# A change to a kernel

A Trainium2 kernel in raw Bass. Each change is traced through the code before it is run; then its result is given, and at the end why.

## The inputs

From the reference program:

~~~python
D_MODEL = 1024
BATCH = 1
SEQ = 1024
DEPTH = 1
MIX_DIM = D_MODEL
RWKV_HEADS = 8
RWKV_HEAD_DIM = 64
RWKV_DIM = RWKV_HEADS * RWKV_HEAD_DIM
LORA_W = 64
LORA_A = 64
LORA_G = 128
DIFF_HEADS = 4
DIFF_HEAD_DIM = 64
DIFF_DIM = DIFF_HEADS * 2 * DIFF_HEAD_DIM
RWKV_COLS = 3 * RWKV_DIM + LORA_W + LORA_A + LORA_G
DIFF_COLS = 3 * DIFF_DIM
IN_COLS = RWKV_COLS + DIFF_COLS
Q_BLOCK = 128
D_FF = 2816
CONV_WIDTH = 3
DECAY_SCALE = math.exp(-0.5)
RWKV_LN_EPS = 64e-5
NORM_EPS = 1e-6
SUBLN_EPS = 1e-5
NEG_INF = -1e30
CHUNK = 64
HEAD_DIM = 64
H_FOX = 8
H_CHK = 8
W_FOX = H_FOX * HEAD_DIM
W_CHK = H_CHK * HEAD_DIM
LEFT_CHUNKS = 8
MAX_REL = 128
N_REL = 2 * MAX_REL + 1
N_BRANCH = 2
D_FF_2 = 4 * D_MODEL
EPS = 1e-6
NEG = -1e30
N_IN = 3 * W_FOX + H_FOX + 3 * W_CHK + N_BRANCH * D_MODEL
SPLITS = tuple(np.cumsum([W_FOX, W_FOX, W_FOX, H_FOX, W_CHK, W_CHK, W_CHK]).tolist())
_drawn_inputs = setup_inputs
def setup_inputs(seed=0):
    out = dict(first_inputs(seed))
    for name, value in second_inputs(seed + 1).items():
        if name != "x":
            out[name + "_2"] = value
    return out
def setup_inputs(seed=0):
    import zlib
    import numpy as np
    out = dict(_drawn_inputs(seed))
    spreads = {}
    factors = {'k_k': 8.0,
     'ln_x_b': 5.452,
     'lambda_q1': 8.0,
     'conv_b': 3.24,
     'norm1_2': 8.0,
     'rel_bias_2': 3.632,
     'norm2_2': 4.076,
     'final_norm_2': 2.673}
    for name, (base, spread) in spreads.items():
        noise = np.random.default_rng([zlib.crc32(name.encode()), seed]).standard_normal(out[name].shape)
        drawn = base * np.exp(spread * noise) if base else spread * noise
        out[name] = __import__('jax').numpy.asarray(drawn.astype(out[name].dtype))
    for name, factor in factors.items():
        out[name] = (out[name] * factor).astype(out[name].dtype)
    return out
~~~

## The kernel

This version passes the check below. Parts that the changes do not touch are left out, as marked.

~~~python
import math
from contextlib import ExitStack
import numpy as np
import concourse.bass as bass
from concourse import mybir
F32 = mybir.dt.float32
F32R = mybir.dt.float32r
ALU = mybir.AluOpType
ACT = mybir.ActivationFunctionType
AX_X = mybir.AxisListType.X
P = 128
T = 1024
D = 1024
KT = D // P
TT = T // P
HALF = 512
RWKV_TILES = 4
# ... lines 18 to 21 left out
FF_TILES = D_FF // P
FF2_TILES = 4096 // P
IN_TILES = 26
SHIFTED_TILES = 14
WA_TILE, G_TILE = 12, 13
# ... lines 27 to 36 left out
N_REL = 2 * P + 1
REL = BAND + P - 1
# ... lines 39 to 63 left out
CHUNK = 64
class Steps:
    def __init__(self, sem, names):
        self.sem, self.names, self.at = sem, names, 0
        self.index = {name: k for k, name in enumerate(names)}
        assert len(self.index) == len(names)
    def start(self, eng):
        eng.sem_inc(self.sem, len(self.names))
    def done(self, instruction, name):
        assert self.names[self.at % len(self.names)] == name, (name, self.names[self.at % len(self.names)])
        self.at += 1
        instruction.then_inc(self.sem, 1)
    def wait(self, eng, name, j):
        eng.wait_ge(self.sem, j * len(self.names) + (len(self.names) + self.index[name] + 1))
    def wait_last(self, eng, names, j):
        if names:
            self.wait(eng, max(names, key=self.index.get), j)
    def wait_iterations(self, eng, j):
        eng.wait_ge(self.sem, j * len(self.names) + len(self.names))
def build_program(nc, a, out):
    ctx = ExitStack()
    with ctx:
        base = 16512
        KB = 1024
        def at(name, offset_kb, shape, dt=F32):
            return nc.alloc_sbuf_tensor_at(name, shape, dt, offset=base + int(offset_kb * KB))
        def sem(name):
            return ctx.enter_context(nc.semaphore(name))
# ... lines 92 to 101 left out
        headones = at("headones", 206.25, [P, P])
        small = at("small", 206.75, [P, 64])
        rstd = at("rstd", 144, [P, T])
# ... lines 105 to 107 left out
        y = at("y", 112, [P, KT, T])
# ... lines 109 to 115 stand in the diff
        cneg = at("cneg", 178, [FOX_HEADS, T])
# ... lines 117 to 136 left out
        ps = ctx.enter_context(nc.psum_tensor("ps", [P, 8, HALF], F32))
        def bank2(slot):
            return ps[:, 2 * slot:2 * slot + 2, :]
        residual = dram("residual", (KT, P, T))
        proj1 = dram("proj1", (IN_TILES, P, T))
# ... lines 142 to 150 left out
        wa = at("wa", 88, [P, T])
        gl = at("gl", 92, [P, T])
        chunk_mask = at("chunk_mask", 96, [P, T])
        lora_w = at("lora_w", 100, [P, P])
# ... lines 155 to 158 left out
        ar = at("ar", 104, [P, TT, 2, P])
        bh_t = at("bh_t", 128, [P, TT, P])
# ... lines 161 to 166 stand in the diff
        dec = at("dec", 168, [P, T])
        dec_inv = at("dec_inv", 172, [P, T])
        kk = at("kk", 176, [P, T])
        kb = at("kb", 180, [P, T])
# ... lines 171 to 186 left out
        bonus = at("bonus", 200, [P, TT, 2])
# ... lines 188 to 190 left out
        rk_heads = at("rk_heads", 205.125, [P, RWKV_TILES, 2])
# ... lines 192 to 194 left out
        kh1 = at("kh1", 104, [P, 2, T], F32R)
# ... lines 196 to 212 stand in the diff
        ls = at("ls", 128, [P, 2, T], F32R)
# ... lines 214 to 237 left out
        src_stored = [sem(f"src_stored{s}") for s in range(2)]
# ... lines 239 to 249 left out
        evac_done = sem("evac_done")
# ... lines 251 to 257 stand in the diff
        def col_at(name, i):
# ... lines 259 to 261 left out
        def load_w(sp, n, s, source, first=False):
# ... lines 263 to 265 left out
        def split_hi(act, n, s, first=False):
            act.wait_ge(w_loaded[s], 8 * (n - s) + 16)
            if not first:
                act.wait_ge(mm_done, n - 1)
            nc.scalar.activation(wh[:, s, :, :], wraw[:, s, :, :], ACT.Copy).then_inc(w_hi, 1)
        def split_lo(pool, n, s, first=False):
# ... lines 272 to 339 left out
        def stat_reciprocal(dve, k):
# ... lines 341 to 349 stand in the diff
        gate_w_ready = sem("gate_w_ready")
        masks = sem("masks")
        lora_act = sem("lora_act")
        rk_heads_ready = sem("rk_heads_ready")
        NBLK = TT
        SQUARINGS = 5
# ... lines 356 to 364 stand in the diff
        sc_act = Steps(sem("sc_act"), ["tA0", "tA1"])
        sc_dve = Steps(sem("sc_dve"), ["SB00", "SB01", "SB10", "SB11", "SN0", "SN1"])
        rw_pe = Steps(sem("rw_pe"), ["M00", "N00", "M01", "N01", "tV0", "tV1", "N10", "N11", "bonus", "M10", "M11", "W10", "W11",
# ... lines 368 to 372 left out
        rw_act = Steps(sem("rw_act"), ["m00", "n00", "m01", "n01", "tV0", "tV1", "n10", "n11", "bonus", "m10", "m11",
                                       "n20", "n21", "m20", "m21", "n30", "n31", "m30", "m31", "n40", "n41",
                                       "AV0", "AV1", "tB0", "tB1", "tK0", "tK1", "X00", "X10", "X01", "X11"] +
                       [f"S{c}" for c in range(15)])
        rw_dve = Steps(sem("rw_dve"), ["U10", "V11", "U11", "U20", "V21", "U21", "U30", "V31", "U31", "SK00", "SK01",
                                       "U40", "V41", "U41", "SK10", "SK11", "U50", "U51", "Phi0", "Phi1", "G0", "G1",
                                       "Y0", "Y1"])
        rw_pool = Steps(sem("rw_pool"), ["I0", "I1", "pcI", "bv"])
        out_pe = Steps(sem("out_pe"), ["tY0", "tY1", "gate0", "gate1"])
        out_act = Steps(sem("out_act"), ["square", "root", "ln0", "ln1", "hi"])
        out_dve = Steps(sem("out_dve"), ["sum", "mean", "center", "var", "rr", "norm", "gate0", "gate1"])
        out_pool = Steps(sem("out_pool"), ["lo"])
# ... lines 385 to 418 stand in the diff
# ... lines 419 to 423 left out
        def scores_pe(pe, j, first=False):
# ... lines 425 to 491 left out
        def turn_pe(pe, j, name, of):
            h = int(name[-1])
            bank = 3 if name[1] == "V" else 2
            for i in range(4):
                b = 4 * h + i
                ins = nc.tensor.transpose(ps[:, bank + 4 * h, i * P:(i + 1) * P], of[:, b * P:(b + 1) * P], ident[:, :])
            rw_pe.done(ins, name)
# ... lines 499 to 532 left out
        def local_outputs_pe(pe, j, b):
# ... lines 534 to 540 left out
            if b == NBLK - 1:
                rw_pe.done(ins, "YL")
# ... lines 543 to 556 stand in the diff
# ... lines 557 to 583 left out
            for hh in range(2):
# ... lines 585 to 588 left out
                rw_pe.done(ins, f"AV{hh}")
            pre_pool.wait(pe, "Bh", j)
# ... lines 591 to 597 stand in the diff
                gate_pe(pe, j - 1)
            pre_pool.wait(pe, "Kh", j)
            for h in range(2):
                rw_act.wait(pe, f"tB{h}", j)
# ... lines 602 to 666 left out
        fn_act = nc.scalar.activation
        def prepare_act(act, j, what):
            if what[:4] == "lora":
                h = int(what[-1])
# ... lines 671 to 694 stand in the diff
                sc_pe.wait(act, f"tA{g}", j)
                bank = ps[:, 1 + 4 * g, :].rearrange("p (b h c) -> p b h c", b=4, h=2)
# ... lines 697 to 703 left out
        def level_act(act, j, l, what):
            for hh in range(2):
                to = n_of(l)[:, hh, :, :] if what == "n" else mm_um[:, hh, :, 1, :]
                rw_pe.wait(act, f"{what.upper()}{l}{hh}", j)
                rw_act.done(fn_act(to, ps[:, 4 * hh + (2 if what == "n" else 1), :].rearrange("p (b c) -> p b c", b=NBLK),
                                   ACT.Copy), f"{what}{l}{hh}")
        def turned_act(act, j, k, to):
            for h in range(2):
                rw_pe.wait(act, f"t{k}{h}", j)
                if k == "V" and h == 0:
                    rw_pool.wait(act, "bv", j - 1)
                rw_act.done(fn_act(to[:, 4 * h:4 * h + 4, :], ps[:, (3 if k == "V" else 2) + 4 * h, :], ACT.Copy),
                            f"t{k}{h}")
        def square_out_act(act, j):
            out_dve.wait(act, "center", j)
# ... lines 719 to 783 left out
        def blocks(x):
            return x.rearrange("p (b t) -> p b t", b=TT)
        def chunks(x):
            return x[:, :].rearrange("p (c t) -> p c t", t=CHUNK)
# ... lines 788 to 802 stand in the diff
                part = kb[:, int(what[2]) * (T // 4):(int(what[2]) + 1) * (T // 4)]
# ... lines 804 to 810 stand in the diff
                done(tt(kb[:, :], kk[:, :], iclr[:, :], ALU.mult), "kb")
            elif what == "mixed":
                pre_dve.wait(dve, "kb", j)
# ... lines 814 to 816 left out
            elif what == "decayed":
                pre_act.wait(dve, "Pp", j)
                rw_pe.wait(dve, "SK1", j - 1)
# ... lines 820 to 826 stand in the diff
                pre_dve.wait(dve, "km", j)
                done(tt(ktl[:, :], k, dec_inv[:, :], ALU.mult), "Kt")
                rw_pool.wait(dve, "pcI", j - 1)
# ... lines 830 to 876 left out
            out_dve.done(nc.vector.tensor_reduce(y_mean[:, :, :], yb[:, :, :, :], AX_X, ALU.add), "sum")
# ... lines 878 to 888 left out
        def scale_dve(dve, j):
            out_act.wait(dve, "root", j)
            out_dve.done(nc.vector.reciprocal(y_rs[:, :, :], y_rs[:, :, :]), "rr")
            out_dve.wait(dve, "rr", j)
            out_dve.done(nc.vector.tensor_tensor(yb[:, :, :, :], yb[:, :, :, :],
                                                 y_rs[:, :, :].unsqueeze(3).broadcast_to([P, NBLK, 2, CHUNK]),
                                                 ALU.mult), "norm")
        def rwkv_dve(dve, j):
# ... lines 897 to 902 stand in the diff
# ... lines 903 to 947 left out
        def prepare_pool(pool, j):
            tt = nc.gpsimd.tensor_tensor
            ends = dec[:, CHUNK - 1:T:CHUNK].unsqueeze(2).broadcast_to([P, T // CHUNK, CHUNK])
            rw_pe.wait(pool, "tK1", j - 1)
            pre_dve.wait(pool, "Bt", j)
# ... lines 953 to 959 stand in the diff
                          "lo")
        def rwkv_pool(pool, j):
            tt = nc.gpsimd.tensor_tensor
            rw_pe.wait(pool, "YS", j - 1)
# ... lines 964 to 985 left out
# ... lines 986 to 994 stand in the diff
            ends, made = {}, sum(LEAD1)
            for b in range(HEADS1):
                for n in range(TT):
                    for g in groups1(n):
                        for u in range(made // UNIT, (made + FILL1[b][n][g]) // UNIT):
# ... lines 1000 to 1006 stand in the diff
            pe, act, dve = ["tv00", "s00", "tv01", "s01"], ["vt00", "vt01", "ex000", "ex001"], ["sl0", "mx000", "mx001"]
            for b in range(HEADS1 + 1):
# ... lines 1009 to 1021 left out
                for n in range(TT):
# ... lines 1023 to 1034 left out
                    if n >= 4:
                        dve.append(f"pt{b}{n}1")
# ... lines 1037 to 1045 stand in the diff
                    if more:
# ... lines 1047 to 1057 left out
        d1_pe, d1_act, d1_dve = (Steps(sem(name), names)
                                 for name, names in zip(("d1_pe", "d1_act", "d1_dve"), d1_names()))
        d1_loaded = sem("d1_loaded")
        hl1_hi = sem("hl1_hi")
# ... lines 1062 to 1064 left out
        parked1_stored = sem("parked1_stored")
        park1_loaded = [sem(f"park1_loaded{t}") for t in range(HEADS1)]
        def source1(n):
# ... lines 1068 to 1075 stand in the diff
        def d1_program_pe(pe):
            mm = nc.tensor.matmul
            made = [0]
            turned = [[]]
            def fill(count):
                for _ in range(count):
                    u, k = divmod(made[0], UNIT)
                    n = FIRST1 + u
                    s = n % 2
# ... lines 1085 to 1094 stand in the diff
                    made[0] += 1
            def bank_free(use):
                for steps, name in turned[0]:
                    steps.wait(pe, name, 0)
# ... lines 1099 to 1129 left out
            def turn_output(b, h):
                d1_dve.wait(pe, f"on{b}{TT - 1}", 0)
                bank_free([(d1_act, f"ot{b}{h}"), (d1_dve, f"lo{b}{h}")])
                for i in range(4):
                    ins = nc.tensor.transpose(ps[:, 4, i * P:(i + 1) * P], osb1[b % 2][:, 4 * h + i, :], ident[:, :])
                d1_pe.done(ins, f"to{b}{h}")
            def output(b, n):
                d1_act.wait(pe, f"pt{b}{n}0", 0)
                if n >= 4:
                    d1_dve.wait(pe, f"pt{b}{n}1", 0)
                d1_act.wait(pe, f"vt{b}1", 0)
                if n:
                    d1_dve.wait(pe, f"os{b}{n - 1}", 0)
                elif b:
                    d1_dve.wait(pe, f"os{b - 1}{TT - 1}", 0)
                for k in range(n + 1):
                    ins = mm(ps[:, 5, n % 4 * P:n % 4 * P + P], pt1[:, n % 2, k * P:(k + 1) * P], vt1[b % 2][:, k, :],
                             start=k == 0, stop=k == n)
                d1_pe.done(ins, f"o{b}{n}")
# ... lines 1149 to 1156 left out
            for b in range(HEADS1):
                for n in range(TT):
# ... lines 1159 to 1169 left out
                        turn_values(b + 1, 1)
# ... lines 1171 to 1180 stand in the diff
                for h in range(2):
                    d1_pe.wait(act, f"tv{b}{h}", 0)
                    if b >= 2:
                        d1_pe.wait(act, f"o{b - 2}{TT - 1}", 0)
# ... lines 1185 to 1204 left out
            def output(b, h):
                d1_pe.wait(act, f"to{b}{h}", 0)
                act.wait_ge(parked1_stored, 32 * b)
                d1_act.done(fn(ost1[:, h, :], ps[:, 4, :], ACT.Copy, scale=small[:, 4:5]), f"ot{b}{h}")
# ... lines 1209 to 1217 left out
            for b in range(HEADS1):
# ... lines 1219 to 1222 left out
                for n in range(TT):
# ... lines 1224 to 1244 left out
                    if n == TT - 1 and b + 1 < HEADS1:
                        values(b + 1)
# ... lines 1247 to 1257 stand in the diff
            def slope(b):
                if b:
                    d1_dve.wait(dve, f"mx{b - 1}{TT - 1}1", 0)
# ... lines 1261 to 1287 left out
            def output(b, n):
                d1_pe.wait(dve, f"o{b}{n}", 0)
                d1_dve.done(nc.vector.tensor_copy(osb1[b % 2][:, n, :], ps[:, 5, n % 4 * P:n % 4 * P + P]), f"os{b}{n}")
# ... lines 1291 to 1301 left out
            def evac(u):
# ... lines 1303 to 1309 stand in the diff
                    tile = ORDER1[FIRST1 + u]
                    dve.wait_ge(evac_done, FIRST1 + u + 1)
                    dve.wait_ge(shift_done, 1)
                    nc.vector.tensor_tensor(diff_t[:, :], shifted[:, 0:T], shifted[:, 1:T + 1], ALU.subtract)\
# ... lines 1314 to 1320 stand in the diff
# ... lines 1321 to 1324 left out
            for b in range(HEADS1):
# ... lines 1326 to 1330 left out
                for n in range(TT):
# ... lines 1332 to 1337 left out
                    if n >= 4:
                        d1_pe.wait(dve, f"t{b}{n}1", 0)
# ... lines 1340 to 1349 stand in the diff
# ... lines 1350 to 1354 left out
# ... lines 1355 to 1365 stand in the diff
                d1_pe.wait(sp, f"tv{b - 1}1", 0)
# ... lines 1367 to 1372 left out
            sp.dma_start(vraw1[:, :], proj1[22 + b]).then_inc(d1_loaded, 16)
        def d1_program_sp(sp):
            for b in range(HEADS1 + 1):
# ... lines 1376 to 1386 stand in the diff
                sp.dma_start(to[:, 4 + t, :].bitcast(F32), parked1[t, half]).then_inc(park1_loaded[t], 16)
            sp.wait_ge(parked1_stored, 32 * HEADS1)
            rw_pe.wait(sp, "bonus", last)
# ... lines 1390 to 1400 left out
        PAIRS, FOX_PAIRS = 8, 4
# ... lines 1402 to 1411 left out
        LEAD = [6, 6]
# ... lines 1413 to 1437 left out
        TURN_BANK = turn_banks()
# ... lines 1439 to 1477 left out
        a2_pe, a2_act, a2_dve = (Steps(sem(name), names)
                                 for name, names in zip(("a2_pe", "a2_act", "a2_dve"), a2_names()))
# ... lines 1480 to 1491 left out
        STAGES1 = 16 * 9
# ... lines 1493 to 1519 left out
            def fill(count):
                for _ in range(count):
                    u, k = divmod(made[0], UNIT)
                    n = U_GATES + u
                    s = n % 2
                    kt, part, h = k // 6, k % 6 // 2, k % 2
                    if k == 0:
                        pe.wait_ge(w_lo, n + 1)
                        pe.wait_ge(evac_done, n)
                    w = (wh, wh, wl)[part]
                    x = (xh, xl, xh)[part]
                    ins = mm(ps[:, 6 + h, :], w[:, s, kt, :], x[:, kt, h * HALF:(h + 1) * HALF],
                             start=kt == 0 and part == 0, stop=kt == KT - 1 and part == 2)
                    if k == UNIT - 1:
                        ins.then_inc(mm_done, 1)
                    made[0] += 1
# ... lines 1536 to 1640 left out
            def output(b, h):
                a2_pe.wait(act, f"o{b}{2 * h + 1}", 0)
                if b < PAIRS - 1:
                    act.wait_ge(parked_stored[h], 32 * b)
                    to = ost[:, h, :]
                else:
                    to = xh[:, b, h * HALF:(h + 1) * HALF]
                a2_act.done(fn(to, ps[:, 5, :], ACT.Copy), f"ot{b}{h}")
# ... lines 1649 to 1966 left out
        ff1_act = Steps(sem("ff1_act"), [f"{x}{t}" for t in range(2) for x in ("cg", "cv", "ge", "h")])
        ff1_dve = Steps(sem("ff1_dve"), [f"{x}{t}" for t in range(2) for x in ("ag", "bg", "av", "bv", "m", "l")])
# ... lines 1969 to 2063 left out
        def _(sp):
# ... lines 2065 to 2070 left out
            for n in range(2, FIRST1 + 3):
# ... lines 2072 to 2076 left out
                if n == FIRST1 + 1:
                    sp.wait_ge(hi1_stored[0], 16 * 3)
                    sp.wait_ge(lo1_stored[0], 16 * 3)
                    sp.wait_ge(stage_stored[0], 16)
                    d1_loads(sp, 0)
            for s in range(2):
# ... lines 2083 to 2110 stand in the diff
                if j >= 2:
# ... lines 2112 to 2208 left out
                sp.dma_start(out[t * P:(t + 1) * P, :], y[:, t, :]).then_inc(out_stored, 16)
            sp.wait_ge(out_stored, 16 * TT)
        @block.gpsimd
        def _(pool):
            for steps in (pre_pool, rw_pool, out_pool):
                steps.start(pool)
            pool.sem_inc(d_lo, 1)
            nc.gpsimd.memset(ident[:, :], 0.0).then_inc(consts, 1)
            nc.gpsimd.memset(ones[:, :], 1.0).then_inc(consts, 1)
# ... lines 2218 to 2259 left out
            for n in range(2, IN_TILES + 2):
                split_lo(pool, n, n % 2)
                c = n - 2
                if c < 8:
# ... lines 2264 to 2272 stand in the diff
            for n in range(U_OUT + 2, U_UP + 2):
# ... lines 2274 to 2313 left out
                    split_lo(pool, U_UP2 + 2 * c + k, (U_UP2 + k) % 2)
# ... lines 2315 to 2321 stand in the diff
            nc.scalar.activation(small[:, 4:5], col("diff_subln", 0), ACT.Copy, scale=1.0 - LAM_INIT)\
# ... lines 2323 to 2332 left out
            for u in range(FIRST1):
                s = u % 2
                split_hi(act, u + 2, s)
                act.wait_ge(evac_done, u + 1)
# ... lines 2337 to 2356 stand in the diff
# ... lines 2357 to 2418 left out
# ... lines 2419 to 2425 stand in the diff
# ... lines 2426 to 2441 left out
            for s in range(2):
                unit_products(pe, s, s, 0, first=True)
# ... lines 2444 to 2453 stand in the diff
            for j in range(RWKV_TILES):
# ... lines 2455 to 2511 left out
            for k in range(2):
                unit_products(pe, U_UP2 + 2 * c + k, (U_UP2 + k) % 2)
# ... lines 2514 to 2520 stand in the diff
            nc.vector.memset(shifted[:, 0:1], 0.0).then_inc(shift_done, 1)
# ... lines 2522 to 2546 left out
            for u in range(FIRST1):
                k = u % 2
# ... lines 2549 to 2565 stand in the diff
# ... lines 2566 to 2674 left out
~~~

## The check

Each version is built for the chip and then run in the instruction-level simulator with its race detector on. The run must end, and the outputs must be finite and agree with the reference within bounds. A version can fail by a data race, a semaphore race, a deadlock, NaN or inf, wrong values, a read of memory that it has not written, or a refusal by the build. The simulator fills memory that was never written with NaN and refuses most reads of bytes that still belong to an earlier tile.

## Change 1, to the kernel above

~~~diff
--- before.py
+++ after.py
@@ -109,7 +109,8 @@
         xin = at("xin", 112, [P, TT, D])
         shifted = at("shifted", 148, [P, T + 8])
         stage = at("stage", 153, [P, 2, T])
-        diff_t = at("diff_t", 161, [P, T])
+        stage1 = at("stage1", 188, [P, 2, T])
+        diff_t = at("diff_t", 196, [P, T])
         fa = at("fa", 166, [FOX_HEADS, T])
         fa_abs = at("fa_abs", 170, [FOX_HEADS, T])
         fa_ones = at("fa_ones", 174, [FOX_HEADS, T])
@@ -161,6 +162,7 @@
         kh_t = at("kh_t", 132, [P, TT, P])
         v_t = at("v_t", 136, [P, TT, P])
         rkv = at("rkv", 16, [P, 3, T])
+        rkv0 = [at("r0", 132, [P, T]), at("k0", 136, [P, T]), at("v0", 124, [P, T])]
         sg = at("sg", 156, [P, T])
         iclr = at("iclr", 160, [P, T])
         css = at("css", 164, [P, T])
@@ -196,17 +198,17 @@
         kl1 = at("kl1", 112, [P, T], F32R)
         vraw1 = at("vraw1", 116, [P, T])
         vt1 = [at("vt1_0", 120, [P, TT, P]), at("vt1_1", 124, [P, TT, P])]
-        abias = at("abias", 128, [P, T])
+        abias = at("abias", 152.25, [P, T])
         pt1 = at("pt1", 132, [P, 2, T])
-        osb1 = [at("osb1_0", 140, [P, TT, P]), at("osb1_1", 200, [P, TT, P])]
-        pbuf1 = at("pbuf1", 165, [P, 3, 2, T])
-        ost1 = at("ost1", 189, [P, 2, HALF], F32R)
-        ost1_lo = at("ost1_lo", 193, [P, 2, HALF], F32R)
-        sq_out = at("sq_out", 197, [P, P])
-        negmax1 = at("negmax1", 197.5, [P, TT, 2])
-        rowsum1 = at("rowsum1", 197.625, [P, TT, 2])
-        weight1 = at("weight1", 197.75, [P, TT])
-        osq1 = at("osq1", 197.875, [P, TT])
+        osb1 = [at("osb1_0", 156.25, [P, TT, P]), at("osb1_1", 200, [P, TT, P])]
+        pbuf1 = at("pbuf1", 161.25, [P, 3, 2, T])
+        ost1 = at("ost1", 128, [P, 2, HALF], F32R)
+        ost1_lo = at("ost1_lo", 140, [P, 2, HALF], F32R)
+        sq_out = at("sq_out", 102, [P, P])
+        negmax1 = at("negmax1", 102.5, [P, TT, 2])
+        rowsum1 = at("rowsum1", 102.625, [P, TT, 2])
+        weight1 = at("weight1", 102.75, [P, TT])
+        osq1 = at("osq1", 102.875, [P, TT])
         hs1 = at("hs1", 165, [P, 2, T], F32R)
         ls1 = at("ls1", 173, [P, 2, T], F32R)
         hs = at("hs", 120, [P, 2, T], F32R)
@@ -251,7 +253,6 @@
         shift_done = sem("shift_done")
         stage_ready = sem("stage_ready")
         stage_stored = [sem(f"stage_stored{s}") for s in range(2)]
-        phase = sem("phase")
         marks = sem("marks")
         def col(name, i, n=1):
             return cols[:, COL[name] + i:COL[name] + i + n]
@@ -341,9 +342,6 @@
             dve.wait_ge(stat_root, k + 1)
             nc.vector.reciprocal(rstd[:, :], rstd[:, :]).then_inc(rstd_ready, 1)
             dve.wait_ge(rstd_ready, k + 1)
-        def phase_end(eng, k):
-            eng.drain().then_inc(phase, 1)
-            eng.wait_ge(phase, 4 * k)
         lora_ready = sem("lora_ready")
         lora_w_ready = sem("lora_w_ready")
         rkv_ready = sem("rkv_ready")
@@ -356,9 +354,12 @@
         UNIT = 6 * KT
         MASKS = 15
         ROWS = [slice(0, CHUNK), slice(CHUNK, P)]
-        pre_pe = Steps(sem("pre_pe"), ["d0", "i0", "d1", "i1", "n0", "n1"])
-        pre_act = Steps(sem("pre_act"), ["w0", "a0", "w1", "a1", "ksq", "r0", "r1", "P", "Pi", "Pp"])
-        pre_dve = Steps(sem("pre_dve"), ["css", "cp", "clamp", "rc0", "rc1", "rc2", "rc3", "kk", "kb", "ka", "km",
+        pre_pe = Steps(sem("pre_pe"), ["d0", "i0", "d1", "i1"])
+        pre_norm = Steps(sem("pre_norm"), ["n0", "n1"])
+        pre_act = Steps(sem("pre_act"), ["w0", "a0", "w1", "a1", "P", "Pi", "Pp"])
+        pre_root = Steps(sem("pre_root"), ["ksq", "r0", "r1"])
+        pre_sum = Steps(sem("pre_sum"), ["css", "cp"])
+        pre_dve = Steps(sem("pre_dve"), ["clamp", "rc0", "rc1", "rc2", "rc3", "kk", "kb", "ka", "km",
                                          "A", "R", "Bt", "Kt", "pc"])
         pre_pool = Steps(sem("pre_pool"), ["Bh", "Kh", "z"])
         sc_pe = Steps(sem("sc_pe"), ["SB0", "SB1", "SN", "tA0", "tA1"])
@@ -385,34 +386,43 @@
         block = ctx.enter_context(nc.Block())
         def tile64(to, left, right, **kw):
             return nc.tensor.matmul(to, left, right, **kw)
-        def prepare_pe(pe, j, what, first=False):
+        def rkv_of(j, k):
+            return rkv[:, k, :] if j else rkv0[k][:, :]
+        def lora_bank(j, k):
+            return 3 + 4 * k if j else k
+        def norm_bank(j, h):
+            return 2 + 4 * h if j else 4 + h
+        def prepare_pe(pe, j, what):
             mm = nc.tensor.matmul
             if what == "lora0" or what == "lora1":
                 h = int(what[-1])
                 half = slice(h * HALF, (h + 1) * HALF)
                 if h == 0:
                     pe.wait_ge(lora_w_ready, 32 * j + 32)
-                if h == 0 and not first:
+                if h == 0 and j:
                     rw_act.wait(pe, "bonus", j - 1)
                 elif h == 1:
                     pre_act.wait(pe, "w0", j)
-                pre_pe.done(mm(ps[:, 3, :], lora_w[0:64, :], wa[0:64, half], start=True, stop=True), f"d{h}")
-                if h == 0 and not first:
+                pre_pe.done(mm(ps[:, lora_bank(j, 0), :], lora_w[0:64, :], wa[0:64, half], start=True, stop=True), f"d{h}")
+                if h == 0 and j:
                     rw_act.wait(pe, "tV1", j - 1)
                 elif h == 1:
                     pre_act.wait(pe, "a0", j)
-                pre_pe.done(mm(ps[:, 7, :], lora_w[64:128, :], wa[64:128, half], start=True, stop=True), f"i{h}")
+                pre_pe.done(mm(ps[:, lora_bank(j, 1), :], lora_w[64:128, :], wa[64:128, half], start=True, stop=True), f"i{h}")
             else:
-                pre_act.wait(pe, "ksq", j)
-                if not first:
+                pre_root.wait(pe, "ksq", j)
+                if j:
                     rw_act.wait(pe, "n41", j - 1)
                 for h in range(2):
-                    pre_pe.done(mm(ps[:, 2 + 4 * h, :], headones[:, :], kk[:, h * HALF:(h + 1) * HALF], start=True,
+                    pre_norm.done(mm(ps[:, norm_bank(j, h), :], headones[:, :], kk[:, h * HALF:(h + 1) * HALF], start=True,
                                    stop=True), f"n{h}")
         def scores_of_block(pe, j, b):
             if b == 0:
                 pre_dve.wait(pe, "Bt", j)
-                rw_dve.wait(pe, "G1", j - 1)
+                if j:
+                    rw_dve.wait(pe, "G1", j - 1)
+                else:
+                    pe.wait_ge(evac_done, IN_TILES)
             g, i = b // 4, b % 4
             for hh in range(2):
                 for r in range(2):
@@ -543,14 +553,14 @@
         def rwkv_pe(pe, j):
             last = j == RWKV_TILES - 1
             first_level_pe(pe, j)
-            turn_pe(pe, j, "tV0", rkv[:, 2, :])
-            turn_pe(pe, j, "tV1", rkv[:, 2, :])
+            turn_pe(pe, j, "tV0", rkv_of(j, 2))
+            turn_pe(pe, j, "tV1", rkv_of(j, 2))
             level_pe(pe, j, 1, "N")
             rw_act.wait(pe, "tV0", j)
             pre_pool.wait(pe, "z", j)
             pe.wait_ge(rk_heads_ready, 1)
             for b in range(NBLK):
-                ins = nc.tensor.matmul(ps[:, 3, 2 * b:2 * b + 2], rkv[:, 0, b * P:(b + 1) * P], rk_heads[:, j, :],
+                ins = nc.tensor.matmul(ps[:, 3, 2 * b:2 * b + 2], rkv_of(j, 0)[:, b * P:(b + 1) * P], rk_heads[:, j, :],
                                        start=True, stop=True)
             rw_pe.done(ins, "bonus")
             level_pe(pe, j, 1, "M")
@@ -591,7 +601,7 @@
             if last:
                 rw_act.wait(pe, "n41", j)
             else:
-                pre_act.wait(pe, "r1", j + 1)
+                pre_root.wait(pe, "r1", j + 1)
             turn_pe(pe, j, "tB0", bhc)
             turn_pe(pe, j, "tB1", bhc)
             if j:
@@ -671,24 +681,25 @@
                 half = slice(h * HALF, (h + 1) * HALF)
                 if h == 0:
                     pre_dve.wait(act, "A", j - 1)
-                for k, n, to, bank, bias_ in (("d", "w", sg, 3, "w_decay0"), ("i", "a", iclr, 7, "w_iclr0")):
+                for k, n, to, bank, bias_ in (("d", "w", sg, lora_bank(j, 0), "w_decay0"),
+                                              ("i", "a", iclr, lora_bank(j, 1), "w_iclr0")):
                     pre_pe.wait(act, f"{k}{h}", j)
                     pre_act.done(fn_act(to[:, half], ps[:, bank, :], ACT.Sigmoid, bias=col(bias_, j)), f"{n}{h}")
             elif what == "ksq":
                 act.wait_ge(rkv_ready, 48 * j + 48)
                 pre_dve.wait(act, "Bt", j - 1)
-                pre_act.done(fn_act(kk[:, :], rkv[:, 1, :], ACT.Square, scale=col("k_k", j)), "ksq")
+                pre_root.done(fn_act(kk[:, :], rkv_of(j, 1), ACT.Square, scale=col("k_k", j)), "ksq")
             elif what == "root":
                 for h in range(2):
-                    pre_pe.wait(act, f"n{h}", j)
-                    pre_act.done(fn_act(kb[:, h * HALF:(h + 1) * HALF], ps[:, 2 + 4 * h, :], ACT.Sqrt), f"r{h}")
+                    pre_norm.wait(act, f"n{h}", j)
+                    pre_root.done(fn_act(kb[:, h * HALF:(h + 1) * HALF], ps[:, norm_bank(j, h), :], ACT.Sqrt), f"r{h}")
             else:
                 pre_dve.wait(act, "pc", j - 1)
                 pre_pool.wait(act, "Kh", j - 1)
-                pre_dve.wait(act, "css", j)
+                pre_sum.wait(act, "css", j)
                 pre_act.done(fn_act(dec[:, :], css[:, :], ACT.Exp, scale=-DECAY_SCALE), "P")
                 pre_act.done(fn_act(dec_inv[:, :], css[:, :], ACT.Exp, scale=DECAY_SCALE), "Pi")
-                pre_dve.wait(act, "cp", j)
+                pre_sum.wait(act, "cp", j)
                 pre_act.done(fn_act(sg[:, :], sg[:, :], ACT.Exp, scale=-DECAY_SCALE), "Pp")
         def scores_act(act, j):
             for g in range(2):
@@ -788,15 +799,15 @@
         def prepare_dve(dve, j, what):
             tt, stt = nc.vector.tensor_tensor, nc.vector.scalar_tensor_tensor
             done = pre_dve.done
-            k = rkv[:, 1, :]
+            k = rkv_of(j, 1)
             if what == "sum":
                 pre_act.wait(dve, "w1", j)
                 pre_act.wait(dve, "Pi", j - 1)
-                done(nc.vector.tensor_tensor_scan(css[:, :], chunk_mask[:, :], sg[:, :], 0.0, ALU.mult, ALU.add), "css")
-                pre_dve.wait(dve, "css", j)
-                done(tt(sg[:, :], css[:, :], sg[:, :], ALU.subtract), "cp")
+                pre_sum.done(nc.vector.tensor_tensor_scan(css[:, :], chunk_mask[:, :], sg[:, :], 0.0, ALU.mult, ALU.add), "css")
+                pre_sum.wait(dve, "css", j)
+                pre_sum.done(tt(sg[:, :], css[:, :], sg[:, :], ALU.subtract), "cp")
             elif what == "clamp":
-                pre_act.wait(dve, "r1", j)
+                pre_root.wait(dve, "r1", j)
                 done(nc.vector.tensor_scalar(kb[:, :], kb[:, :], 1e-12, None, ALU.max), "clamp")
                 pre_dve.wait(dve, "clamp", j)
             elif what[:2] == "rc":
@@ -804,7 +815,7 @@
                 done(nc.vector.reciprocal(part, part), what)
             elif what == "keys":
                 pre_dve.wait(dve, "rc3", j)
-                pre_pe.wait(dve, "n1", j)
+                pre_norm.wait(dve, "n1", j)
                 done(stt(out=kk[:, :], in0=k, scalar=col("k_k", j), in1=kb[:, :], op0=ALU.mult, op1=ALU.mult), "kk")
                 pre_dve.wait(dve, "kk", j)
                 pre_act.wait(dve, "a1", j)
@@ -820,7 +831,7 @@
                 rw_dve.wait(dve, "G1", j - 1)
                 done(stt(out=ar[:, :, 0, :], in0=blocks(kk[:, :]), scalar=-1.0, in1=blocks(sg[:, :]), op0=ALU.mult,
                          op1=ALU.mult), "A")
-                done(tt(ar[:, :, 1, :], blocks(rkv[:, 0, :]), blocks(dec[:, :]), ALU.mult), "R")
+                done(tt(ar[:, :, 1, :], blocks(rkv_of(j, 0)), blocks(dec[:, :]), ALU.mult), "R")
                 pre_pool.wait(dve, "Kh", j - 1)
                 done(tt(bt[:, :], kb[:, :], dec_inv[:, :], ALU.mult), "Bt")
             else:
@@ -897,6 +908,10 @@
             tt = nc.vector.tensor_tensor
             last = j == RWKV_TILES - 1
             strict_scores_dve(dve, j)
+            if j == 0:
+                for s in range(2):
+                    dve.wait_ge(stage_stored[s], STAGES1)
+                prepare_dve(dve, 0, "ends")
             if j:
                 center_dve(dve, j - 1)
                 var_dve(dve, j - 1)
@@ -953,7 +968,7 @@
             pre_pool.done(tt(chunks(bhc), chunks(bt), ends, ALU.mult), "Bh")
             pre_dve.wait(pool, "Kt", j)
             pre_pool.done(tt(chunks(khc), chunks(ktl), ends, ALU.mult), "Kh")
-            pre_pool.done(tt(rkv[:, 0, :], rkv[:, 0, :], rkv[:, 1, :], ALU.mult), "z")
+            pre_pool.done(tt(rkv_of(j, 0), rkv_of(j, 0), rkv_of(j, 1), ALU.mult), "z")
         def lo_pool(pool, j):
             out_act.wait(pool, "hi", j)
             out_pool.done(nc.gpsimd.tensor_tensor(xl[:, j, :], y_mix[:, :], xh[:, j, :].bitcast(F32), ALU.subtract),
@@ -986,9 +1001,9 @@
         HEADS1, FIRST1 = DIFF_HEADS, 12
         ORDER1 = [*range(14, 26), 12, 13, 0, 4, 8, 1, 5, 9, 2, 6, 10, 3, 7, 11]
         THREE1 = [[12], [12], [12], [12], [12, 12], [12, 12], [12, 12], [12, 12]]
-        FOUR1 = [[16], [16], [16], [16], [16, 16], [16, 32], [12, 12], [12, 12]]
-        LEAD1, TAIL1 = [12, 12], [24]
-        FILL1 = [[[6], [6], [6], [6], *THREE1[4:]], FOUR1, FOUR1, [*THREE1[:6], [6, 6], [6, 6]]]
+        MIDDLE1 = [[9], [9], [9], [9], *THREE1[4:]]
+        LEAD1, TAIL1 = [12, 12], [24, 12, 12, 12, 12, 24, 48]
+        FILL1 = [[[6], [6], [6], [6], *THREE1[4:]], MIDDLE1, MIDDLE1, [*THREE1[:6], [6, 6], [6, 6]]]
         def groups1(n):
             return range(n // 4 + 1)
         def unit_ends1():
@@ -1000,7 +1015,7 @@
                             ends.setdefault((b, n), []).append(u)
                         made += FILL1[b][n][g]
             assert made + sum(TAIL1) == 14 * UNIT, made
-            ends[HEADS1, 0] = [13]
+            ends[HEADS1, 0] = [11, 12, 13]
             return ends
         ENDS1 = unit_ends1()
         def d1_names():
@@ -1037,9 +1052,10 @@
                     if n in (2, 3) and b:
                         pe.append(f"to{b - 1}{n - 2}")
                         act.append(f"ot{b - 1}{n - 2}")
-                        dve.append(f"lo{b - 1}{n - 2}")
                     if n:
                         dve.append(f"os{b}{n - 1}")
+                    if n in (2, 3) and b:
+                        dve.append(f"lo{b - 1}{n - 2}")
                     if n + 1 < TT:
                         act.append(f"sc{b}{n + 1}")
                         dve.append(f"pb{b}{n + 1}")
@@ -1068,8 +1084,12 @@
             if n < IN_TILES:
                 return w_cols(a["w_in"], ORDER1[n] * P)
             return w_cols(a["w_out"], (n - IN_TILES) * P)
+        def fill_slot(u):
+            return 1 if u == 12 else 3
         def stage1_free(eng, u):
-            if u >= 2 and u - 2 < 8:
+            if u == 0:
+                eng.wait_ge(src_stored[1], 16 * 4)
+            elif u >= 2 and u - 2 < 8:
                 eng.wait_ge(hl1_lo, u - 1)
             elif u >= 2:
                 eng.wait_ge(stage_stored[u % 2], 16 * ((u - 2 - 8) // 2 + 1))
@@ -1085,10 +1105,10 @@
                     kt, part, h = k // 6, k % 6 // 2, k % 2
                     if k == 0:
                         pe.wait_ge(w_lo, n + 1)
-                        pe.wait_ge(evac_done, n)
+                        pe.wait_ge(evac_done, n if u < 12 else n - 1)
                     w = (wh, wh, wl)[part]
                     x = (xh, xl, xh)[part]
-                    ins = mm(ps[:, 6 + h, :], w[:, s, kt, :], x[:, kt, h * HALF:(h + 1) * HALF],
+                    ins = mm(ps[:, 2 * fill_slot(u) + h, :], w[:, s, kt, :], x[:, kt, h * HALF:(h + 1) * HALF],
                              start=kt == 0 and part == 0, stop=kt == KT - 1 and part == 2)
                     if k == UNIT - 1:
                         ins.then_inc(mm_done, 1)
@@ -1171,10 +1191,22 @@
                     output(b, n)
                     if n == TT - 1 and b + 1 < HEADS1:
                         scores(b + 1, 1)
+            b = HEADS1 - 1
             fill(TAIL1[0])
-            turn_output(HEADS1 - 1, 0)
-            turn_output(HEADS1 - 1, 1)
+            turn_output(b, 0)
+            fill(TAIL1[1])
+            turn_output(b, 1)
+            fill(TAIL1[2])
             bank_free([])
+            d1_dve.wait(pe, f"os{b}{TT - 1}", 0)
+            prepare_pe(pe, 0, "norm")
+            fill(TAIL1[3])
+            pe.wait_ge(lora_act, 1)
+            prepare_pe(pe, 0, "lora0")
+            fill(TAIL1[4])
+            prepare_pe(pe, 0, "lora1")
+            fill(TAIL1[5])
+            fill(TAIL1[6])
         def d1_program_act(act):
             fn = nc.scalar.activation
             def values(b):
@@ -1247,11 +1279,22 @@
                         exps(b + 1, 0)
             b = HEADS1 - 1
             square(b, TT - 1)
-            split_hi(act, IN_TILES + 1, 1)
             root(b)
+            act.wait_ge(lora_ready, 16)
+            nc.scalar.activation(wa[0:64, :], wa[0:64, :], ACT.Tanh).then_inc(lora_act, 1)
             output(b, 0)
             output(b, 1)
             store(b)
+            prepare_act(act, 0, "ksq")
+            split_hi(act, IN_TILES - 1, 1)
+            prepare_act(act, 0, "root")
+            prepare_act(act, 0, "lora0")
+            prepare_act(act, 0, "lora1")
+            act.wait_ge(lora_ready, 32)
+            nc.scalar.activation(gl[:, :], gl[:, :], ACT.Sigmoid).then_inc(lora_act, 1)
+            split_hi(act, IN_TILES, 0)
+            prepare_act(act, 0, "decays")
+            split_hi(act, IN_TILES + 1, 1)
         def d1_program_dve(dve):
             tt, stt = nc.vector.tensor_tensor, nc.vector.scalar_tensor_tensor
             shifts = []
@@ -1303,7 +1346,8 @@
                 dve.wait_ge(mm_done, FIRST1 + u + 1)
                 if u:
                     dve.wait_ge(stage_ready, u)
-                nc.vector.tensor_tensor(shifted[:, 1:T + 1], bank2(3), rstd[:, :], ALU.mult).then_inc(evac_done, 1)
+                nc.vector.tensor_tensor(shifted[:, 1:T + 1], bank2(fill_slot(u)), rstd[:, :], ALU.mult)\
+                    .then_inc(evac_done, 1)
                 shifts.append(u)
             def shift():
                 for u in shifts:
@@ -1314,7 +1358,7 @@
                         .then_inc(shift_done, 1)
                     dve.wait_ge(shift_done, u + 2)
                     dve.wait_ge(stage_stored[u % 2], 16 * (2 + u // 2))
-                    stt(out=stage[:, u % 2, :], in0=diff_t[:, :], scalar=col("mu_shift", tile),
+                    stt(out=stage1[:, u % 2, :], in0=diff_t[:, :], scalar=col("mu_shift", tile),
                         in1=shifted[:, 1:T + 1], op0=ALU.mult, op1=ALU.add).then_inc(stage_ready, 1)
                 shifts.clear()
             for s in range(2):
@@ -1340,10 +1384,10 @@
                         d1_pe.wait(dve, f"o{b}{n - 2}", 0)
                         size = (n - 3) * P
                         d1_dve.done(nc.vector.tensor_copy(pt1[:, n % 2, HALF:HALF + size], ps[:, 4, 0:size]), f"pt{b}{n}1")
+                    if n:
+                        output(b, n - 1)
                     if n in (2, 3) and b:
                         low(b - 1, n - 2)
-                    if n:
-                        output(b, n - 1)
                     if n + 1 < TT:
                         combine(b, n + 1)
                     shift()
@@ -1355,11 +1399,19 @@
             b = HEADS1 - 1
             output(b, TT - 1)
             shift()
-            evac(13)
             normed(b)
-            shift()
             low(b, 0)
             low(b, 1)
+            evac(11)
+            shift()
+            for what in ("clamp", "rc0", "rc1", "rc2", "rc3", "sum"):
+                prepare_dve(dve, 0, what)
+            evac(12)
+            shift()
+            for what in ("keys", "mixed", "decayed"):
+                prepare_dve(dve, 0, what)
+            evac(13)
+            shift()
         def d1_loads(sp, b):
             if b:
                 d1_pe.wait(sp, f"s{b - 1}{TT - 1}", 0)
@@ -1376,11 +1428,20 @@
                 for n in range(TT if b < HEADS1 else 1):
                     if n == 5 and b + 1 < HEADS1:
                         d1_loads(sp, b + 1)
+                    if b == HEADS1:
+                        sp.wait_ge(stage_stored[0], 16 * 5)
+                        sp.wait_ge(stage_stored[1], 16 * 4)
+                        d1_pe.wait(sp, f"s{b - 1}{TT - 1}", 0)
+                        for to, of in ((wa, WA_TILE), (gl, G_TILE)):
+                            sp.dma_start(to[:, :], proj1[of]).then_inc(lora_ready, 16)
+                        d1_pe.wait(sp, f"o{b - 1}{TT - 1}", 0)
+                        for k in (1, 0, 2):
+                            sp.dma_start(rkv0[k][:, :], proj1[RWKV_TILES * k]).then_inc(rkv_ready, 16)
                     for u in ENDS1.get((b, n), ()):
                         if u + 3 < 16:
                             load_w(sp, FIRST1 + u + 3, (u + 3) % 2, source1(FIRST1 + u + 3))
                         sp.wait_ge(stage_ready, u + 1)
-                        sp.dma_start(proj1[ORDER1[FIRST1 + u]], stage[:, u % 2, :]).then_inc(stage_stored[u % 2], 16)
+                        sp.dma_start(proj1[ORDER1[FIRST1 + u]], stage1[:, u % 2, :]).then_inc(stage_stored[u % 2], 16)
         def d1_reload(sp):
             last = RWKV_TILES - 1
             def load(t, half, to):
@@ -2083,28 +2144,25 @@
                 sp.wait_ge(hi1_stored[s], 16 * 4)
                 sp.wait_ge(lo1_stored[s], 16 * 4)
                 sp.wait_ge(stage_stored[s], 16 * 2)
-            d1_program_sp(sp)
-            d1_pe.wait(sp, f"s{HEADS1 - 1}{TT - 1}", 0)
-            for to, of in ((wa, WA_TILE), (gl, G_TILE)):
-                sp.dma_start(to[:, :], proj1[of]).then_inc(lora_ready, 16)
             def lora_weights(j):
                 pre_pe.wait(sp, "i1", j - 1)
                 sp.dma_start(lora_w[0:64, :], a["w_decay_up"][:, j * P:(j + 1) * P]).then_inc(lora_w_ready, 16)
                 sp.dma_start(lora_w[64:128, :], a["w_iclr_up"][:, j * P:(j + 1) * P]).then_inc(lora_w_ready, 16)
             def rwkv_loads(j):
-                pre_dve.wait(sp, "Kt", j - 1)
-                rw_pe.wait(sp, "bonus", j - 1)
+                if j >= 2:
+                    pre_dve.wait(sp, "Kt", j - 1)
+                    rw_pe.wait(sp, "bonus", j - 1)
                 for k in range(3):
                     sp.dma_start(rkv[:, k, :], proj1[RWKV_TILES * k + j]).then_inc(rkv_ready, 16)
             def gate_weights(j):
                 out_pe.wait(sp, "gate1", j - 1)
                 sp.dma_start(gate_w[:, :], a["w_gate_up"][:, j * P:(j + 1) * P]).then_inc(gate_w_ready, 16)
             lora_weights(0)
+            gate_weights(0)
+            d1_program_sp(sp)
             for s in range(2):
                 sp.wait_ge(stage_stored[s], STAGES1)
             sp.wait_ge(mm_done, IN_TILES)
-            rwkv_loads(0)
-            gate_weights(0)
             for j in range(1, RWKV_TILES):
                 lora_weights(j)
                 rwkv_loads(j)
@@ -2264,9 +2322,10 @@
                     pool.wait_ge(hl1_hi, c + 1)
                     if c >= 2:
                         pool.wait_ge(lo1_stored[c % 2], 16 * (c // 2))
-                    nc.gpsimd.tensor_tensor(ls1[:, c % 2, :], stage[:, c % 2, :], hs1[:, c % 2, :].bitcast(F32),
+                    nc.gpsimd.tensor_tensor(ls1[:, c % 2, :], stage1[:, c % 2, :], hs1[:, c % 2, :].bitcast(F32),
                                             ALU.subtract).then_inc(hl1_lo, 1)
-            phase_end(pool, 1)
+            for s in range(2):
+                pool.wait_ge(stage_stored[s], STAGES1)
             prepare_pool(pool, 0)
             for j in range(RWKV_TILES):
                 rwkv_pool(pool, j)
@@ -2315,7 +2374,7 @@
             split_down_lo(pool, DOWN1 + DOWN2 - 1)
         @block.scalar
         def _(act):
-            for steps in (pre_act, sc_act, rw_act, out_act, d1_act, a2_act, ff1_act,
+            for steps in (pre_act, pre_root, sc_act, rw_act, out_act, d1_act, a2_act, ff1_act,
                           ff2_act):
                 steps.start(act)
             act.wait_ge(cols_ready, 16)
@@ -2337,20 +2396,13 @@
                 if u < 8:
                     if u >= 2:
                         act.wait_ge(hi1_stored[s], 16 * (u // 2))
-                    nc.scalar.activation(hs1[:, s, :], stage[:, s, :], ACT.Copy).then_inc(hl1_hi, 1)
+                    nc.scalar.activation(hs1[:, s, :], stage1[:, s, :], ACT.Copy).then_inc(hl1_hi, 1)
                     act.wait_ge(hl1_hi, u + 1)
                     act.dma_start(qk1_hi[u], hs1[:, s, :].bitcast(F32)).then_inc(hi1_stored[s], 16)
                 else:
-                    act.dma_start(proj1[ORDER1[u]], stage[:, s, :]).then_inc(stage_stored[s], 16)
+                    act.dma_start(proj1[ORDER1[u]], stage1[:, s, :]).then_inc(stage_stored[s], 16)
             d1_program_act(act)
-            act.wait_ge(lora_ready, 32)
-            nc.scalar.activation(wa[0:64, :], wa[0:64, :], ACT.Tanh).then_inc(lora_act, 1)
-            nc.scalar.activation(gl[:, :], gl[:, :], ACT.Sigmoid).then_inc(lora_act, 1)
-            for s in range(2):
-                act.wait_ge(stage_stored[s], STAGES1)
-            phase_end(act, 1)
-            for what in ("lora0", "lora1", "ksq", "root", "decays"):
-                prepare_act(act, 0, what)
+            act.wait_ge(parked1_stored, 32 * HEADS1)
             for j in range(RWKV_TILES):
                 rwkv_act(act, j)
             for kt in range(KT):
@@ -2419,7 +2471,7 @@
             token_roots_act(act, DOWN1 + DOWN2 - 1)
         @block.tensor
         def _(pe):
-            for steps in (pre_pe, sc_pe, rw_pe, out_pe, d1_pe, a2_pe):
+            for steps in (pre_pe, pre_norm, sc_pe, rw_pe, out_pe, d1_pe, a2_pe):
                 steps.start(pe)
             pe.sem_inc(down_done, 1)
             pe.wait_ge(consts, 8)
@@ -2444,10 +2496,7 @@
             for n in range(2, FIRST1):
                 unit_products(pe, n, n % 2)
             d1_program_pe(pe)
-            phase_end(pe, 1)
             pe.wait_ge(lora_act, 2)
-            for what in ("lora0", "lora1", "norm"):
-                prepare_pe(pe, 0, what, first=True)
             for b in range(NBLK):
                 scores_of_block(pe, 0, b)
             scores_pe(pe, 0, first=True)
@@ -2514,7 +2563,7 @@
                 token_products(pe, ff2_dve, c - 1 + k, DOWN1 - 1 + c + k, (c - 1 + k) % 2)
         @block.vector
         def _(dve):
-            for steps in (pre_dve, sc_dve, rw_dve, out_dve, d1_dve, a2_dve, ff1_dve,
+            for steps in (pre_dve, pre_sum, sc_dve, rw_dve, out_dve, d1_dve, a2_dve, ff1_dve,
                           ff2_dve):
                 steps.start(dve)
             dve.sem_inc(down_added, 1)
@@ -2549,17 +2598,12 @@
                 dve.wait_ge(mm_done, u + 1)
                 stage1_free(dve, u)
                 if u < 4:
-                    nc.vector.scalar_tensor_tensor(out=stage[:, k, :], in0=bank2(k), scalar=0.125, in1=rstd[:, :],
+                    nc.vector.scalar_tensor_tensor(out=stage1[:, k, :], in0=bank2(k), scalar=0.125, in1=rstd[:, :],
                                                    op0=ALU.mult, op1=ALU.mult).then_inc(evac_done, 1)
                 else:
-                    nc.vector.tensor_tensor(stage[:, k, :], bank2(k), rstd[:, :], ALU.mult).then_inc(evac_done, 1)
+                    nc.vector.tensor_tensor(stage1[:, k, :], bank2(k), rstd[:, :], ALU.mult).then_inc(evac_done, 1)
             d1_program_dve(dve)
-            phase_end(dve, 1)
-            dve.wait_ge(parked1_stored, 32 * HEADS1)
-            for what in ("sum", "clamp", "rc0", "rc1", "rc2", "rc3", "keys", "mixed", "decayed"):
-                prepare_dve(dve, 0, what)
             scores_dve(dve, 0)
-            prepare_dve(dve, 0, "ends")
             for j in range(RWKV_TILES):
                 rwkv_dve(dve, j)
             for kt in range(KT):
~~~

### Trace

1. Inventory, in diff order.
- `stage1` 188-196 is new. `diff_t` moves to 196-200.
- `rkv0` is new: r0 132-136, k0 136-140, v0 124-128.
- abias, osb1_0, pbuf1, ost1, ost1_lo, sq_out and the small statistics move.
- The semaphore `phase` and `phase_end` go.
- pre_pe, pre_act and pre_dve are split by adding pre_norm, pre_root and pre_sum.
- `prepare_pe`/`prepare_act`/`prepare_dve` use `rkv_of`, `lora_bank` (0,1 at j=0) and `norm_bank` (4,5 at j=0).
- "ends" moves into `rwkv_dve(0)`.
- FILL1/TAIL1/ENDS1 change. "lo" and "os" swap in the DVE order. `fill_slot` puts u=12 on banks 2,3.
- The tails of PE, ACT and DVE carry the preparation of j=0.
- SP loads wa, gl and rkv0 inside `d1_program_sp`. lora_w and gate_w load earlier.
- Pool waits on `stage_stored`.

2. Space among printed buffers, in KiB.
- `shifted` is 1032*4 = 4128 bytes, 148 to 152.03. abias is 152.25-156.25, osb1_0 156.25-160.25, pbuf1 161.25-185.25.
- hs1 165-173 and ls1 173-181 stay below stage1 at 188. diff_t ends at 200, where osb1_1 begins.
- ost1 128-132, pt1 132-140, ost1_lo 140-144, rstd 144-148. sq_out at 102 clears lora_w (100-100.5).
- These live sets are disjoint. The place of gate_w is left out.

3. Unit counts. FILL1 b=0 is 24+96 = 120. MIDDLE1 is 36+96 = 132, twice. The last is 48+48+24 = 120. With LEAD 24 the sum is 528 = 11*48. TAIL1 sums to 144, so 672 = 14*48 and the assert holds. Units 11, 12 and 13 end after tail entries 2, 5 and 6, matching `ends[HEADS1, 0] = [11, 12, 13]` and the three `evac` calls.

4. Can the tails deadlock?
- u=11 ends in TAIL1[2]. ACT `split_hi(25)` needs mm_done 24, met by it.
- PE "norm" needs ksq. ksq needs rkv_ready 48, which SP issues after o37, and PE has already issued that.
- u=13 (n=25) needs evac_done 24, given by `evac(11)` before clamp.
- Splits 26 and 27 need mm_done 25 and 26. PE needs w_lo 26 for u=13, supplied by split 25.
- DVE "sum" needs w1 and a PE lora1 after fill(TAIL1[4]), none of which needs `evac(12)`.
- No cycle appears.

5. PSUM: u=12 uses banks 2,3, norm 4,5, lora 0,1, u=11/13 banks 6,7. Bank 5 waits os37, bank 4 `bank_free([])`. First scores wait `evac_done, IN_TILES`. The banks are kept apart.

6. DRAM read after store. SP waits stage_stored[0] >= 80 and [1] >= 64. The lead phase stored two per slot (u=8..11). Then u=0,2,4 give 5 and u=1,3 give 4. ORDER1[12..16] is 12,13,0,4,8, exactly the five tiles loaded. u=5 would reuse slot 1, but DVE waits for 64 on it first, so 64 cannot be a mixture.

7. The new wait on the LoRA loads. SP runs `for to, of in ((wa, WA_TILE), (gl, G_TILE)): sp.dma_start(to[:, :], proj1[of]).then_inc(lora_ready, 16)`. No wait separates the two transfers. ACT now does `act.wait_ge(lora_ready, 16)` and at once rewrites `wa[0:64, :]` with Tanh. Do the first 16 belong to wa?
- The Trainium skill's DMA page says each participating engine adds 1 on its own, that completion is not FIFO per issuing engine, and that two DMAs in flight sharing one semaphore can fill each other's count.
- With both in flight, 12 increments from wa and 4 from gl give 16 while four engines of wa are outstanding.
- The old code waited for 32, where no mixture is possible.
- Could something between order wa's completion? SP next waits on `d1_pe` o37, which concerns PE, not the DMA. ACT's preceding `root(b)` does not wait on it.
- Nothing printed closes this. The wait can be met by different increments, and Tanh may touch wa while its load is still writing.

8. rkv_ready: all users at j=0 wait 48 for three loads. `rkv_loads(1)` follows `mm_done, IN_TILES`. PE reaches that count through w_lo 26, which needs split 25, which ACT issues after ksq. So j=1's increments cannot stand in for j=0's.

9. r0/k0/v0 destinations: pt1 and vt1[1] are last read by o37, and SP waits o37. Overwriting is the other side.
- kh_t (132) covers r0. PE waits "z" before bonus, and tK comes later, so r0's readers are done.
- v_t (136-140) covers k0. `turned_act(…, "V", …)` waits only for rw_pe tV0 and tV1 and rw_pool bv of j-1.
- k0 is still read by DVE "Kt", now inside `rwkv_dve(0)` after the strict scores, and by Pool "z".
- PE waits "z" only after `rw_act.wait(pe, "tV0", j)`, too late to order the v_t write.
- `first_level_pe` and the body of `rwkv_act` are left out; no printed line closes this. It looks like a second fault, a data race, later in the run.

10. Other reused bytes. kk, kb and css lie in pbuf1. ksq follows rkv_ready, which follows o37 and so the last score reads. sg (156) covers osb1_0, last read by to21 during b=3. Kt's target may touch stage1, and its `stage_stored[s], STAGES1` waits (2+7 = 9 stores per slot, 144) come first. Pool has the same waits. bh_t covers ost1, and ACT waits `parked1_stored, 32 * HEADS1` before `rwkv_act`.

11. Step orders: pre_dve at j=0 runs clamp, rc0-3, kk…Bt, then Kt, pc in "ends", matching the list. pre_act runs w0,a0,w1,a1,P,Pi,Pp. pre_root and pre_norm are each on one engine. All new Steps are started by their incrementing engine.

12. Weighing. Two places stay open: the `lora_ready` wait of 16 shared by two transfers in flight, met first, and the k0/v_t overlap in the first RWKV tile. The first lets increments of wa and gl mix. The forecast is a semaphore race at that wait, with the data race over 136-140 as the alternative if the mixed count is not reported.

Verdict before the run: it fails with a semaphore race (chance of passing: 9 in 100).

### Result

The version failed with a semaphore race.

~~~text
SemaphoreRace: Activation (I-2159) waits for semaphore $127 lora_ready >= 16, which can be met by SP (I-345) (incremented it to 16) and also by SP (I-346) (incremented it to 32): on hardware the wait may pass after either.
~~~

## Trying a fix

Step 7 found this fault: Activation I-2159 is the wait for 16 before Tanh, and SP I-345 and I-346 are the wa and gl loads. The repair counts both loads, as 32 does. Step 9 leaves a separate overlap, k0 under v_t, and that needs an order after Pool's "z".

~~~diff
--- before.py
+++ after.py
@@ -724,4 +724,6 @@
                 if k == "V" and h == 0:
                     rw_pool.wait(act, "bv", j - 1)
+                    if j == 0:
+                        pre_pool.wait(act, "z", 0)
                 rw_act.done(fn_act(to[:, 4 * h:4 * h + 4, :], ps[:, (3 if k == "V" else 2) + 4 * h, :], ACT.Copy),
                             f"t{k}{h}")
@@ -1281,5 +1283,5 @@
             square(b, TT - 1)
             root(b)
-            act.wait_ge(lora_ready, 16)
+            act.wait_ge(lora_ready, 32)
             nc.scalar.activation(wa[0:64, :], wa[0:64, :], ACT.Tanh).then_inc(lora_act, 1)
             output(b, 0)
@@ -1291,5 +1293,4 @@
             prepare_act(act, 0, "lora0")
             prepare_act(act, 0, "lora1")
-            act.wait_ge(lora_ready, 32)
             nc.scalar.activation(gl[:, :], gl[:, :], ACT.Sigmoid).then_inc(lora_act, 1)
             split_hi(act, IN_TILES, 0)
~~~

Only the two LoRA loads increment lora_ready, so 32 admits no mixture, and SP issues both before anything that needs Tanh. The added wait orders the v_t write after "Kt" and "z", the last readers of k0. Its risk is a cycle if the left-out strict scores need a V copy, which is unlikely since they come before it. The larger risk is a left-out buffer that shares v0 or the moved statistics. Chance of passing: 66 in 100.

The patched version failed with a data race.

~~~text
RaceCondition: Single-core race (core 0)
WRITE(mm_n0_123) without proper synchronization with prior op READ(shifted_65) which is DVE instruction #412, but this WRITE is only synchronized with DVE instructions through #411.
Prior Instruction I-18058 : DVE TensorScalarPtr wait:S[stage_stored1]>=128 out=[dt.float32@stage1_67_set+1024:[[2048, 128], [1, 1024]]] in=[dt.float32@diff_t_68_set:[[1024, 128], [1, 1024]], dt.float32@cols_54_set+19:[[267, 128], [1, 1]], dt.float32@shifted_65_set+1:[[1032, 128], [1, 1024]]] op0=AluOpType.mult reverse0=False op1=AluOpType.add reverse1=False apply_transpose=False is_tensor_scalar_addr=False is_scalar_tensor_tensor=True is_tensor_tensor_scan=False negate_second_output=False  update:S[stage_ready]++1
[cut]
~~~

### A second try, on top of the first

The run shows the semaphore race gone; another fault it hid now shows. DVE #412, I-18058, waits stage_stored1 >= 128 = 16 * (2 + 13 // 2), so it is the product of unit 13 that reads `shifted`. The write of mm_n0 knows DVE only through #411, likely the subtraction before it; the writer's line is cut, but it is likely a score copy. Removing `phase_end(dve, 1)`, a drain, set it off: `scores_dve(dve, 0)` starts with no wait on that product. Moving the stage_stored waits below the strict scores left them too late. A repair needs the product complete before the write of `mm_n0`. SP stores unit 13 only after stage_ready 14, so the STAGES1 waits can stand before `scores_dve`. ACT lost the same waits, and DVE lost the parked1_stored wait covering the reads of ost1_lo.

~~~diff
--- before.py
+++ after.py
@@ -912,6 +912,4 @@
             strict_scores_dve(dve, j)
             if j == 0:
-                for s in range(2):
-                    dve.wait_ge(stage_stored[s], STAGES1)
                 prepare_dve(dve, 0, "ends")
             if j:
@@ -2405,4 +2403,6 @@
             d1_program_act(act)
             act.wait_ge(parked1_stored, 32 * HEADS1)
+            for s in range(2):
+                act.wait_ge(stage_stored[s], STAGES1)
             for j in range(RWKV_TILES):
                 rwkv_act(act, j)
@@ -2605,4 +2605,8 @@
                     nc.vector.tensor_tensor(stage1[:, k, :], bank2(k), rstd[:, :], ALU.mult).then_inc(evac_done, 1)
             d1_program_dve(dve)
+            dve.wait_ge(stage_ready, 14)
+            for s in range(2):
+                dve.wait_ge(stage_stored[s], STAGES1)
+            dve.wait_ge(parked1_stored, 32 * HEADS1)
             scores_dve(dve, 0)
             for j in range(RWKV_TILES):
~~~

Fourteen increments of stage_ready cover units 0 to 13, and nine stores a slot make 144, so the last read of `shifted` ends before DVE or ACT writes a score tile. ACT issues its last split and head stores before its own waits, so no cycle should arise. The preparation in the tail still overlaps the last units. A left-out buffer written by that preparation or by Pool may hold another race. Chance of passing: 66 in 100.

The patched version passed the check.

The run confirms that the three edits of this try together clear the reported race; the patched version was not run on a chip. The two tries together cure both faults but add more order than needed: Tanh also waits for `gl`, and the first scores wait for the last stores and the parked stores. `stage_ready` 14 is implied by STAGES1. The ACT pair, the `parked1_stored` wait and the "z" wait were not tested alone and rest on left-out lines. The engine that writes `mm_n0` is not shown, so the run does not tell which of the added waits removed the race. "Moving the stage_stored waits" is false: the change added DVE's pair; before it ACT and SP had one each, and the `phase` barrier made DVE wait for ACT's.

## Why change 1 failed

The rule for the first fault comes from the Trainium skill's DMA page: each participating SDMA engine adds 1 by itself, completion is not FIFO per issuing engine, and two DMAs in flight on one semaphore can fill each other's count. Before change 1, ACT waited for 32, the full sum, so only both complete loads could pass it.

A chip can be harmed there. Tanh could read old rows of `wa`, or have its result overwritten by the late load.

The second rule is that a buffer whose last reader is a compute instruction may be reused only when the reuse is ordered after that reader's completion, by a wait, direct or through a chain, on it or on a later compute instruction of its engine, or by an explicit drain. Before the change each of the four compute engines drained and then waited for `phase`, which covered every earlier DVE read. The waits that replaced it name single events. `evac_done` 26 says that `shifted` has been filled for unit 13, but not that the last product has finished reading it, as `stage_ready` 14, or the store that follows it, does.

The trace in hindsight. The forecast was right. Step 7 decided it: 12 increments from `wa` plus 4 from `gl` reach 16. Its remark that `root(b)` orders nothing rests on a left-out body.

The second fault, the reuse of `shifted`, appears in no step. Step 2 compares the printed buffers only, and the place of `mm_n0` is left out. Step 10 takes up the late `stage_stored` waits for the target of "Kt", not for the scores that run before them.

Step 9's overlap, the write of `v_t` (136-140) over `k0` while "z" and "Kt" may still read it, was never reported: the first run stopped at the semaphore race, and both patched versions carry the wait that the first try added for it. Whether the left-out body of `rwkv_act` orders it anyway stays open. In the patched version `turned_act` waits for "z" before the V copy at j = 0.

To carry over. When a change lowers a wait from the sum of several DMA increments to a part of it, so that one buffer can be used early, check that every increment on that semaphore that the wait does not count is ordered after the wait, or after the increments that it does count. When it also removes a barrier, list the last accesses to every buffer that is reused after it, and check that a wait, direct or through a chain, or an explicit drain orders the reuse after each of them has completed.
